# Layer mixing sparse attention, S5, convolution, gates, and a Strassen-style feed-forward

A Trainium2 kernel in Tile, and a series of changes to it. Each change is traced through the code, then its result is given.

The kernel normalises 1024 tokens and mixes three branches (sparse attention, an S5 state-space scan and a short convolution) through gates. It then runs a feed-forward network whose large products are formed from seven block products. TensorE mostly multiplies operands that `split` cuts into a high and a low float32r part; ScalarE and VectorE evacuate PSUM, and GpSimd takes some elementwise work. Most of SBUF is handed out as 44 pages and 14 half pages by tag, PSUM as four single banks and two double ones, and intermediate rows spill to DRAM tiles such as `spill_a`. Python generators interleave the phases, so the order in which lines are traced decides which writer each reader depends on. Semaphores are generated from those dependencies.

## The inputs

The reference program's inputs, by name, type and shape:

~~~text
x: float32 [1, 1024, 1024]
mix_norm_g: float32 [1, 1024]
w_in: float32 [1, 1024, 6424]
ssm_lam_re: float32 [1, 32, 64]
ssm_lam_im: float32 [1, 32, 64]
ssm_b_re: float32 [1, 32, 64, 16]
ssm_b_im: float32 [1, 32, 64, 16]
ssm_c_re: float32 [1, 32, 16, 64]
ssm_c_im: float32 [1, 32, 16, 64]
ssm_d: float32 [1, 512]
ssm_log_dt: float32 [1, 32]
ssm_w_glu: float32 [1, 512, 2048]
conv_w: float32 [1, 3, 512]
conv_w_out: float32 [1, 512, 1024]
q_norm_g: float32 [1, 64]
k_norm_g: float32 [1, 3, 64]
cmp_pe: float32 [1, 2, 32, 64]
cmp_w1: float32 [1, 2, 2048, 256]
cmp_w2: float32 [1, 2, 256, 64]
nsa_w_o: float32 [1, 512, 1024]
w_out: float32 [1, 1024, 1024]
ffn_norm_g: float32 [1, 1024]
ffn_w_gate_up: float32 [1, 1024, 5632]
ffn_w_down: float32 [1, 2816, 1024]
~~~

## The kernel

This version passes the check below. Parts that the changes do not touch are left out, as marked.

~~~python
from contextlib import ExitStack
import concourse.bass as bass
import concourse.tile as tile
from concourse import mybir
from concourse._compat import with_exitstack
from concourse.masks import make_identity
F32 = mybir.dt.float32
F32R = mybir.dt.float32r
I32 = mybir.dt.int32
AF = mybir.ActivationFunctionType
OP = mybir.AluOpType
AX = mybir.AxisListType
P = 128
S = 1024
D = 1024
NT = S // P
KD = D // P
HALF = 512
EPS = 1e-6
BIG = 1e30
C_U, C_B, C_C, C_X, C_Q = 0, 512, 1024, 1536, 2048
C_KC, C_VC, C_KS, C_VS, C_KW, C_VW, C_NG, C_MG = 2560, 2688, 2816, 2944, 3072, 3200, 3328, 3352
D_FF = 2816
NF = D_FF // P
R_CW, R_LR, R_PE, R_LI, R_QG, R_KG, R_DT = 16, 28, 44, 76, 92, 93, 96
N_ROWS = 112
class Trunk:
    def __init__(self, ctx, tc, ins, out):
        self.ctx, self.tc, self.nc = ctx, tc, tc.nc
        self.i, self.out = ins, out
        self.pool = ctx.enter_context(tc.tile_pool(name="pages", bufs=1))
        self.psum = ctx.enter_context(tc.tile_pool(name="psum", bufs=1, space=bass.MemoryType.PSUM))
        self.dram = ctx.enter_context(tc.tile_pool(name="spill", bufs=1, space=bass.MemoryType.DRAM))
    N_PAGES = 44
    N_HALF = 14
    def page(self, name, dt=F32):
        return self.pool.tile([P, 1024], dt, tag="pg", name=name, bufs=self.N_PAGES)
    def half(self, name, dt=F32):
        return self.pool.tile([P, 512], dt, tag="hp", name=name, bufs=self.N_HALF)
    def const(self, name, shape, dt=F32):
        return self.pool.tile(shape, dt, tag=name, name=name, bufs=1)
    def acc(self, name="acc"):
        return self.psum.tile([P, 512], F32, tag="bank", name=name, bufs=4)
    def wide(self, name="wide"):
        return self.psum.tile([P, 1024], F32, tag="wide", name=name, bufs=2)
    def split(self, hi, lo, src):
        self.nc.scalar.activation(hi, src, AF.Copy)
        self.nc.vector.tensor_tensor(lo, src, hi.bitcast(F32), op=OP.subtract)
    def split_scaled(self, hi, lo, src, g):
        self.nc.scalar.activation(hi, src, AF.Identity, scale=g)
        self.nc.vector.scalar_tensor_tensor(lo, src, g, hi.bitcast(F32), op0=OP.mult, op1=OP.subtract)
    def stream(self, specs):
        self.specs, self.raw, self.parts = list(specs), {}, {}
        self.at = 0
        for n in range(self.AHEAD):
            self._fetch(n)
    AHEAD = 2
    LOOK = 1
    def _fetch(self, n):
        if n >= len(self.specs) or n in self.raw:
            return
        t = self.page("raw")
        for dst, src in self.specs[n](t):
            self.nc.sync.dma_start(dst, src)
        self.raw[n] = t[:, :self.specs[n].used]
# ... lines 66 to 76 left out
    def weights(self, key=None):
        n = self.at
        assert self.specs[n].key == key, (n, self.specs[n].key, key)
        for m in range(self.LOOK + 1):
            self._split(n + m)
        self.at += 1
        r = self.parts[n]
        self.parts[n] = None
        return r
    def cols(self, w, k0, nk, c0, nc_, key=None):
        def f(t):
            return [(t[:, :nk * nc_].rearrange("p (k c) -> p k c", k=nk),
                     w[k0 * P:(k0 + nk) * P, c0:c0 + nc_].rearrange("(k p) c -> p k c", p=P))]
        f.used, f.key = nk * nc_, key
        return f
    def prod(self, out, w, m, ks, start=True, stop=True):
        hi, lo = w
        mh, ml = m
# ... lines 95 to 102 left out
    def run(self, g):
        for _ in g:
            pass
    def fill(self, n):
        if self.filler is None:
            return
        for _ in range(n):
            try:
                next(self.filler)
            except StopIteration:
                self.filler = None
                return
    filler = None
    def drain(self):
        if self.filler is not None:
            self.run(self.filler)
            self.filler = None
# ... lines 120 to 158 left out
    def masks(self):
# ... lines 160 to 172 left out
        nc.vector.tensor_scalar(self.hide, ic, 0.0, -BIG, op0=OP.is_gt, op1=OP.mult)
    def norm_row(self, x, ss, act=0):
        nc = self.nc
        nc.scalar.activation(ss, ss, AF.Sqrt, bias=self.eps, scale=1.0 / D)
        nc.vector.reciprocal(ss, ss)
        xn = self.page("xn")
        if act:
            nc.scalar.activation(xn, x, AF.Copy, scale=ss)
        else:
            nc.vector.tensor_scalar(xn, x, ss, None, op0=OP.mult)
        return xn
    def square_sum(self, x, ss_col):
        self.nc.scalar.activation(self.page("junk"), x, AF.Square, accum_out=ss_col)
    def load_x(self, t):
        x = self.page("x")
        self.nc.sync.dma_start(x, self.i["x"][0, t * P:(t + 1) * P, :])
        return x
    def h_block(self, t, xn):
        nc = self.nc
        s = slice(t * P, (t + 1) * P)
        banks = [self.acc() for _ in range(4)]
        cut = lambda k: banks[k % 4][:, k // 4 * P:k // 4 * P + P]
        for k in range(KD):
            nc.tensor.transpose(cut(k), xn[:, k * P:(k + 1) * P], self.ident)
        for k in range(KD):
            self.split_scaled(self.hh[k][:, s], self.hl[k][:, s], cut(k), self.gn[:, k:k + 1])
    def kv_rows(self):
# ... lines 200 to 205 left out
        W = [self.weights() for _ in range(5)]
        A, B = (W[0], W[2]), (W[1], W[3], W[4])
        for t in range(NT):
# ... lines 209 to 219 left out
            v = ps.rearrange("p (b c) -> p b c", b=2)
            kr = self.kraw[t // 4][:, t % 4]
            nc.scalar.activation(kr.rearrange("p (b c) -> p b c", b=2), v[:, :, 0:128], AF.Copy)
            nc.vector.tensor_copy(self.G[:, t], ps[:, 768:792])
            for br in range(2):
                vv = v[:, br, 128:256].rearrange("p (g d) -> p g d", g=2)
                dst = self.V[br][t // 4][:, t % 4]
                nc.scalar.activation(dst[:, :, 0:64], vv, AF.Copy)
                nc.vector.tensor_tensor(dst[:, :, 64:128], vv, dst[:, :, 0:64].bitcast(F32), op=OP.subtract)
            sq = self.half("sq")
            nc.vector.tensor_tensor(sq[:, :256], kr, kr, op=OP.mult)
            nc.vector.tensor_reduce(self.ssk[:, t], sq[:, :256].rearrange("p (n d) -> p n d", d=64), axis=AX.X, op=OP.add)
            if t > 4:
                next(self.side, None)
    def rstd(self, ss):
        self.nc.scalar.activation(ss, ss, AF.Sqrt, bias=self.eps[:ss.shape[0]], scale=1.0 / 64)
        self.nc.vector.reciprocal(ss, ss)
    def k_stacks(self, h):
        nc = self.nc
        if h == 0:
            self.KS = [[(self.page("kh", F32R), self.page("kl", F32R)) for _ in range(2)] for _ in range(2)]
        t4 = slice(4 * h, 4 * h + 4)
        self.rstd(self.ssk[:, t4])
        kr = self.kraw[h].rearrange("p t (n d) -> p (t n) d", d=64)
        rs = self.ssk[:, t4].rearrange("p t n -> p (t n)")
        kd = self.page("kd").rearrange("p (n d) -> p n d", d=64)
        for half in range(2):
            n = slice(half * 8, half * 8 + 8)
            nc.vector.tensor_tensor(kd[:, n], kr[:, n], rs[:, n, None].to_broadcast([P, 8, 64]), op=OP.mult)
        s = slice(h * HALF, h * HALF + HALF)
        for br in range(2):
            ps = self.acc()
            for j in range(4):
                n = j * 4 + br * 2
                nc.tensor.transpose(ps[:, j * P:(j + 1) * P], kd[:, n:n + 2].rearrange("p n d -> p (n d)"), self.ident)
            for kv in range(2):
                own, other = (slice(r * 64, r * 64 + 64) for r in (kv, 1 - kv))
                g = self.par[own, R_KG + 1 + br:R_KG + 2 + br]
                hi, lo = (x[:, s] for x in self.KS[br][kv])
                self.split_scaled(hi[own], lo[own], ps[own], g)
                nc.scalar.activation(hi[other], hi[own].bitcast(F32), AF.Copy)
                nc.vector.tensor_copy(lo[other], lo[own].bitcast(F32))
            self.fill(16)
    def q_rows(self):
        nc = self.nc
        W = [self.weights() for _ in range(4)]
        self.q, self.ssq = [], self.const("ssq", [P, NT, 8])
        for t in range(NT):
            ps = self.acc()
            tok = slice(t * P, (t + 1) * P)
            yield from self.prod(ps, (lambda k: self.hh[k][:, tok], lambda k: self.hl[k][:, tok]),
                                 (lambda k: W[k // 2][0][:, (k % 2) * 512:(k % 2) * 512 + 512],
                                  lambda k: W[k // 2][1][:, (k % 2) * 512:(k % 2) * 512 + 512]), range(KD))
            q = self.half("q")
            nc.scalar.activation(q, ps, AF.Copy)
            sq = self.half("sq")
            nc.vector.tensor_tensor(sq, q, q, op=OP.mult)
            nc.vector.tensor_reduce(self.ssq[:, t], sq.rearrange("p (n d) -> p n d", d=64), axis=AX.X, op=OP.add)
            self.q.append(q)
            for _ in range(2):
                next(self.side, None)
    def block(self, w, m, ks, evac):
        wh = lambda k: w[0][:, k * P:(k + 1) * P]
        wl = lambda k: w[1][:, k * P:(k + 1) * P]
        for half in range(2):
            s = slice(half * HALF, half * HALF + HALF)
            ps = self.acc()
            yield from self.prod(ps, (wh, wl), (lambda k: m[0][k][:, s], lambda k: m[1][k][:, s]), ks)
            evac(half, s, ps)
    def cmp_rows(self, half):
# ... lines 290 to 294 left out
        for which in range(2):
            A = self.cA[which]
# ... lines 297 to 381 left out
    def gate_values(self):
        nc = self.nc
        g = self.G.rearrange("p t c -> p (t c)")
        nc.scalar.activation(g, g, AF.Tanh, scale=0.5)
        nc.vector.tensor_scalar(g, g, 0.5, 0.5, op0=OP.mult, op1=OP.add)
# ... lines 387 to 430 left out
    def cmp_flip(self, pc):
# ... lines 432 to 437 left out
        for h in range(4):
            r = slice(h * 32, h * 32 + 32)
            for z in range(2):
                self.nc.sync.dma_start(self.pc[z][r, :, h].bitcast(F32), parts[z][r].bitcast(F32).rearrange("p (k q) -> p k q", k=2))
    def cmp_out(self, kv):
        for z in range(2):
            self.nc.tensor.matmul(self.o, self.VC[:, kv], self.pc[z][:, kv].rearrange("p h q -> p (h q)"), start=z == 0,
                                  stop=False, skip_group_check=True)
    def scores(self, t, kv, pair, br):
        nc = self.nc
        nb = t + 1 if br == 0 else min(t + 1, 5)
# ... lines 449 to 481 left out
        yield True
    def scale(self, unit=None):
        while self.unscaled and (unit is None or any(x[0] == unit for x in self.unscaled)):
            _, p, r = self.unscaled.pop(0)
            self.nc.scalar.activation(p, p, AF.Copy, scale=r)
            if unit is None:
                return
    def small(self):
        return self.pool.tile([P, 8], F32, tag="small", name="small", bufs=6)
# ... lines 491 to 524 left out
    def pace(self, n):
        self.credit += n * self.FR[self.t]
        self.fill(int(self.credit))
        self.credit -= int(self.credit)
    def o_out(self, t, kv, ob):
        nc = self.nc
        tmp = self.half("otmp")
# ... lines 532 to 540 left out
    def attention(self):
        self.spill_o = [self.dram.tile([P, 1024], F32, tag=f"so{a}", name=f"so{a}") for a in range(4)]
# ... lines 543 to 548 left out
        DEEP = 2
        def ahead(n):
            if n < len(units) and units[n][0] not in seen:
                seen.add(units[n][0])
                pcs[units[n][0]] = self.cmp_scores(units[n][0])
            for m in range(n + 1):
                if m < len(units) and next(gens[m], None):
                    self.pace(4)
                    return
# ... lines 558 to 561 left out
        for n, u in enumerate(units):
# ... lines 563 to 577 left out
            for c in range(0, unit[2], 2):
# ... lines 579 to 582 left out
                if c == 0 and (pair, br) == (0, 0):
                    self.cmp_out(kv)
            while todo:
                ahead(n + DEEP)
                todo -= 1
        self.flush()
    FR = (1.2, 0.8, 0.6, 0.52, 0.46, 0.44, 0.43, 0.42)
    def gates(self):
        nc = self.nc
        self.spill_g = [[self.dram.tile([P, 1024], F32, tag=f"sg{b}_{d}", name=f"sg{b}_{d}") for d in range(KD)]
                        for b in range(3)]
        for b in range(3):
            for d in range(KD):
                w = self.weights("g")
                def evac(half, s, ps):
                    o = self.half("tg")
                    nc.scalar.activation(o, ps, AF.Tanh, scale=0.5)
                    nc.sync.dma_start(self.spill_g[b][d][:, s], o)
                yield from self.block(w, (self.hh, self.hl), range(KD), evac)
    def u_block(self, q, beside=None):
        nc = self.nc
        ut = self.page("ut").rearrange("p (j n) -> p j n", j=8)
        def evac(half, s, ps):
            nc.scalar.activation(ut[:, :, half * 64:half * 64 + 64], ps.rearrange("p (n j) -> p j n", j=8), AF.Copy)
            if beside:
                beside()
        yield from self.block(self.weights(), (self.hh, self.hl), range(KD), evac)
        spill = self.dram.tile([P, 8, P], F32, tag=f"su{q}", name=f"su{q}")
        nc.sync.dma_start(spill, ut)
        self.U[q] = U = self.page("UT").rearrange("p (g n) -> p g n", g=8)
        nc.sync.dma_start(U, spill.rearrange("(g h) j n -> (h j) g n", g=8))
    def u_blocks(self):
        self.tab, self.U = {}, {}
        def ahead():
            yield from self.s5_phases()
            yield from self.s5_tables(0, self.tab)
        steps = ahead()
        def beside():
            for _ in range(11):
                next(steps, None)
        for q in range(3):
            yield from self.u_block(q, beside)
        self.run(steps)
    def conv_rows(self):
        nc = self.nc
        self.cv, self.gp, self.gn_at, last = [], {}, 0, None
        for c in range(4):
# ... lines 630 to 633 left out
            def evac_c(half, s, ps):
                nc.scalar.activation(cb[:, s], ps, AF.Copy)
            def evac_x(half, s, ps):
                nc.scalar.activation(z[:, s], ps, AF.Copy)
                if half == 0:
                    return
                w = [self.par[:, R_CW + k * 4 + c:R_CW + k * 4 + c + 1] for k in range(3)]
                nc.gpsimd.tensor_tensor(z, z, cb, op=OP.mult)
                nc.scalar.activation(cy, z, AF.Copy, scale=w[2])
                nc.vector.scalar_tensor_tensor(cy[:, 1:], z[:, :1023], w[1], cy[:, 1:], op0=OP.mult, op1=OP.add)
                nc.vector.scalar_tensor_tensor(cy[:, 2:], z[:, :1022], w[0], cy[:, 2:], op0=OP.mult, op1=OP.add)
            def evac_b(half, s, ps):
                nc.scalar.activation(cv[:, s], ps, AF.Copy)
                if half:
                    nc.gpsimd.tensor_tensor(cv, cv, cy, op=OP.mult)
# ... lines 649 to 653 left out
        self.cv.append(self.halves(last))
    def cmul(self, eng, o, a, b, t, conj=False):
        (orr, oi), (ar, ai), (br, bi) = o, a, b
        eng.tensor_tensor(t[0], ar, br, op=OP.mult)
        eng.tensor_tensor(t[1], ai, bi, op=OP.mult)
        eng.tensor_tensor(orr, t[0], t[1], op=OP.subtract)
        eng.tensor_tensor(t[0], ar, bi, op=OP.mult)
        eng.tensor_tensor(t[1], ai, br, op=OP.mult)
        eng.tensor_tensor(oi, t[0], t[1], op=OP.add)
    def unit(self, eng, z, t):
        eng.tensor_tensor(t[0], z[0], z[0], op=OP.mult)
        eng.tensor_tensor(t[1], z[1], z[1], op=OP.mult)
        eng.tensor_tensor(t[0], t[0], t[1], op=OP.add)
        eng.tensor_scalar(t[0], t[0], -0.5, 1.5, op0=OP.mult, op1=OP.add)
        eng.tensor_tensor(z[0], z[0], t[0], op=OP.mult)
        eng.tensor_tensor(z[1], z[1], t[0], op=OP.mult)
    def s5_setup(self):
        nc, i = self.nc, self.i
        v = nc.vector
        N = 16
# ... lines 674 to 730 left out
        LP = self.LP
# ... lines 732 to 796 left out
    def turn(self, ep, n, A, et):
        m, k = 1 << n, A.stop - A.start
        w = [self.W[c][:, n, A, None].to_broadcast([P, k, m]) for c in range(2)]
        return self.cmul_steps([x[:, :, m:2 * m] for x in ep], [x[:, :, 0:m] for x in ep], w,
                               [x[:, :k * m].rearrange("p (a m) -> p a m", a=k) for x in et])
    def cmul_steps(self, o, a, b, t):
        v = self.nc.vector
        (orr, oi), (ar, ai), (br, bi) = o, a, b
        for out, x, y, op in ((t[0], ar, br, OP.mult), (t[1], ai, bi, OP.mult), (orr, t[0], t[1], OP.subtract),
                              (t[0], ar, bi, OP.mult), (t[1], ai, br, OP.mult), (oi, t[0], t[1], OP.add)):
            v.tensor_tensor(out, x, y, op=op)
            yield
    def s5_phases(self):
        v = self.nc.vector
        self.e32 = self.page("e32").rearrange("p (c a n) -> p c a n", c=2, a=16)
        e = (self.e32[:, 0], self.e32[:, 1])
        v.memset(e[0][:, :, 0:1], 1.0)
        v.memset(e[1][:, :, 0:1], 0.0)
        et = self.page("et")
        for n in range(5):
            yield from self.turn(e, n, slice(0, 16), (et[:, :512], et[:, 512:]))
    def s5_tables(self, q, out):
        nc = self.nc
        v = nc.vector
        A = slice(4 * q, 4 * q + 4)
# ... lines 822 to 829 left out
        def powers(out, base, k0, neg):
# ... lines 831 to 849 left out
            yield
        yield from powers(cr, self.Cc, 0, True)
        bp = self.page("bp").rearrange("p (c a h k) -> p c a h k", c=2, a=4, k=8)
        yield from powers([bp[:, c].rearrange("p a h k -> p a k h") for c in range(2)], self.Bb, 1, False)
        ep = self.page("ep").rearrange("p (c a n) -> p c a n", c=2, a=4)
        v.tensor_copy(ep[:, :, :, 0:32], self.e32[:, :, A])
        yield
        for n in (5, 6):
            yield from self.turn((ep[:, 0], ep[:, 1]), n, A, t)
        out[q] = bp, cr, bb, ep
    def s5_carry(self, cr):
        cp = self.page("cp").rearrange("p (a g c) -> p a g c", a=4, g=2)
        for c in range(2):
            for g in range(2):
                self.nc.sync.dma_start(cp[c * 64:(c + 1) * 64, :, g].rearrange("p a (d h) -> p a d h", h=16),
                                       cr[c][g * 64:g * 64 + 64, :, 0:8])
        return cp
    def s5_kernel(self, q, cr, bb):
        nc = self.nc
        M = self.page("M").rearrange("p (a g c) -> p a g c", a=4, g=2)
        ps = self.acc()
        for a in range(4):
            for c in range(2):
                nc.tensor.matmul(ps[:32, a * P:(a + 1) * P], bb[:, c, a].rearrange("p g h -> p (g h)"),
                                 cr[c][:, a, 1:9].rearrange("p d h -> p (d h)"), start=c == 0, stop=c == 1)
        kz = self.page("kz")[:32, :960].rearrange("p (a c) -> p a c", a=4)
        nc.gpsimd.memset(kz[:, :, 128:240], 0.0)
        nc.scalar.activation(kz[:, :, 0:128], ps[:32].rearrange("p (a c) -> p a c", a=4), AF.Copy)
        dd = self.half("dd")[:32, :64].rearrange("p (a h) -> p a h", a=4)
        nc.vector.tensor_tensor(dd, self.eye2[:, None, :].to_broadcast([32, 4, 16]),
                                self.dT[:, 4 * q:4 * q + 4, None].to_broadcast([32, 4, 16]), op=OP.mult)
        nc.vector.tensor_tensor(kz[:, :, 112:128], kz[:, :, 112:128], dd, op=OP.add)
        for g in range(2):
            for a in range(4):
                x = kz[g * 16:(g + 1) * 16, a]
                nc.sync.dma_start(M[:, a, g], bass.AP(x.tensor, x.offset, [list(x.ap[0]), [16, 8], [1, P]]))
        self.fill(self.F5)
        return M
    def s5_inputs(self, q, bp):
        nc = self.nc
        B = self.page("Bm").rearrange("p (a g c s) -> p a g c s", a=4, g=2, c=2)
        ps = self.wide()
        for j in range(4):
            for c in range(2):
                nc.tensor.transpose(ps[:, (j * 2 + c) * P:(j * 2 + c + 1) * P],
                                    bp[:, c, j].rearrange("p h k -> p (h k)"), self.ident)
        for c in range(2):
            nc.scalar.activation(B[:, :, :, c], ps.rearrange("p (j c g s) -> p c j g s", j=4, c=2, g=2)[:, c], AF.Copy)
        self.fill(2 * self.F5)
        return B
    def s5_scan(self, q, U, B, ep):
        nc = self.nc
        v = nc.vector
        V = self.page("V5").rearrange("p (c a n) -> p c a n", c=2, a=4)
        ps = self.wide()
        for j in range(8):
            nc.tensor.matmul(ps[:, j * P:(j + 1) * P], B[:, j // 2, j % 2].rearrange("p c s -> p (c s)"), U[:, j],
                             start=True, stop=True)
        pv = ps.rearrange("p (a g n) -> p g a n", a=4, g=2)
        for g in range(2):
            for c in range(2):
                o = V[g * 64:(g + 1) * 64, c]
                if c:
                    nc.scalar.activation(o, pv[c * 64:(c + 1) * 64, g], AF.Copy)
                else:
                    nc.vector.tensor_copy(o, pv[c * 64:(c + 1) * 64, g])
        self.fill(2 * self.F5)
        f = lambda x: x.rearrange("p a n -> p (a n)")
        vr, vi, ec, es = f(V[:, 0]), f(V[:, 1]), f(ep[:, 0]), f(ep[:, 1])
# ... lines 919 to 935 left out
        X = self.page("X5").rearrange("p (a g n) -> p a g n", a=4, g=2)
# ... lines 937 to 949 left out
    def s5_out(self, q, U, M, X, cp):
        nc = self.nc
        Y = self.page("YN")
# ... lines 953 to 965 left out
        self.spill_y = spill = self.dram.tile([P, 8, P], F32, tag=f"sy{q}", name=f"sy{q}")
        nc.sync.dma_start(spill, Y.rearrange("p (g n) -> p g n", g=8))
    def s5_back(self):
        nc, spill = self.nc, self.spill_y
        yT = self.page("yT").rearrange("p (t n) -> p t n", t=8)
        back = spill.rearrange("(t h) g n -> t g h n", t=8)
        for t in range(8):
            nc.sync.dma_start(yT[:, t], back[7 - t])
        self.last = yT
    def s5_parts(self):
        hi, lo = self.page("mhi", F32R), self.page("mlo", F32R)
        cut = lambda x: x.rearrange("p (n t) -> p n t", t=8)
        self.split(cut(hi), cut(lo), self.last.rearrange("p t n -> p n t"))
        self.yT.append((hi, lo))
    F5, F5S = 8, 16
    F5B, due = 3.5, 0.0
    def beat(self):
        self.due += self.F5B
        self.fill(int(self.due))
        self.due -= int(self.due)
    def s5(self):
        self.yT = []
        tab = self.tab
        for q in range(4):
            bp, cr, bb, ep = tab.pop(q)
            M = self.s5_kernel(q, cr, bb)
            cp = self.s5_carry(cr)
            U = self.U[q]
            B = self.s5_inputs(q, bp)
# ... lines 995 to 997 left out
            X = self.s5_scan(q, U, B, ep)
# ... lines 999 to 1010 left out
    def halves(self, x):
        hi = self.page("mhi", F32R)
        lo = self.page("mlo", F32R)
        self.split(hi, lo, x)
        return hi, lo
    def gate_fetch(self, n):
        if n == self.gn_at < 3 * KD:
            self.gn_at += 1
            self.gp[n] = t = self.page("gp")
            self.nc.sync.dma_start(t, self.spill_g[(n // KD + 1) % 3][n % KD])
    def gate_page(self, b, d):
        n = (b - 1) % 3 * KD + d
        for m in range(n, n + 3):
            self.gate_fetch(m)
        return self.gp.pop(n)
    def mix_plain(self, branch, src, first, beside=None):
        nc = self.nc
        m = list(zip(*src))
# ... lines 1029 to 1074 left out
    OUT = (1, 2, 5, 6, 3, 7, 4)
# ... lines 1076 to 1094 left out
    def out_fetch(self, i):
        if i == 0:
            self.right = []
        w, r = self.i["w_out"][0], []
        for z in range(2):
            t = self.page("wo")
            self.nc.sync.dma_start(t, w[(2 * i + z) * P:(2 * i + z + 1) * P, :])
            r += [t[:, :512], t[:, 512:]]
        self.right.append(r)
    def out_start(self):
        self.out_seq = [(p, i) for p in self.OUT for i in range(4)]
        self.out_parts = {}
        for n in range(4):
            self.out_right(n)
# ... lines 1109 to 1122 left out
    def out_rows(self):
# ... lines 1124 to 1126 left out
        self.spill_x = self.dram.tile([S, D], F32, tag="sx", name="sx")
        up = self.ffn_up()
        seq, parts = self.out_seq, {}
        def load(t):
            x2[t] = self.page("x2")
            nc.sync.dma_start(x2[t], self.i["x"][0, t * P:(t + 1) * P, :])
        def split(n):
            if n >= len(seq) or n in parts:
                return
            p, i = seq[n]
            if n not in self.out_parts:
                self.out_right(n)
            r = self.left[i]
            if p in (1, 2):
                t = r.pop(p)
            else:
                t = self.page("lp", F32R)
                self.split(t[:, :512], t[:, 512:], r["src"].pop(p))
            parts[n] = t, self.out_parts.pop(n)
        def mm(ps, n, t):
            p, i = seq[n]
            act, w = parts[n]
            for j, (x, y) in enumerate(((0, 0), (0, 1), (1, 0))):
                nc.tensor.matmul(ps, act[:, x * 512 + t * P:x * 512 + (t + 1) * P], w[:, y * 512:y * 512 + 512],
                                 start=i == 0 and j == 0 and p in (1, 5, 2), stop=i == 3 and j == 2,
                                 skip_group_check=True)
        def into(t, c, ps):
            o = x2[t][:, c * 512:c * 512 + 512]
            v.scalar_tensor_tensor(o, ps, 0.5, o, op0=OP.mult, op1=OP.add)
        def row(t, act, dve=False):
            if dve:
                v.tensor_tensor_reduce(self.page("junk"), x2[t], x2[t], scale=1.0, scalar=0.0, op0=OP.mult, op1=OP.add,
                                       accum_out=ss[:, t:t + 1])
            else:
                self.square_sum(x2[t], ss[:, t:t + 1])
            xn[t] = self.norm_row(x2[t], ss[:, t:t + 1], act)
            nc.sync.dma_start(self.spill_x[t * P:(t + 1) * P, :], x2[t])
            del x2[t]
        INTO = {1: ((0, 0),), 2: ((0, 0),), 5: ((1, 1),), 6: ((0, 1),), 3: ((0, 1),), 7: ((1, 1),), 4: ((1, 0),)}
        for t in range(4):
            load(t)
        first = [self.acc() for _ in range(4)]
        second = None
        for n, (p, i) in enumerate(seq[:-4]):
# ... lines 1171 to 1179 left out
            for t in range(4):
                ps = (first if p in (1, 6, 7) else second)[t]
                mm(ps, n, t)
                if i == 3:
# ... lines 1184 to 1186 left out
            if p == 7 and i < 2:
                row(2 * i, 0)
                row(2 * i + 1, 0)
            if p == 7 and i == 0:
                next(up)
        n0 = len(seq) - 4
        for n in range(n0, n0 + 4):
# ... lines 1194 to 1196 left out
        for t in range(4):
            for n in range(n0, n0 + 4):
                mm(first[t], n, t)
            into(4 + t, 0, first[t])
            if t == 0:
                q += self.quadrants(half0, 4)
            elif t == 1:
                self.operand_b("11", q[:4])
                next(up)
            elif t == 2:
                self.operand_b("21", q[4:])
            if t:
                row(3 + t, t % 2, True)
        row(7, 0, True)
        parts.clear()
        next(up)
        half1 = [xn.pop(4 + j) for j in range(4)]
        b11, b21 = q[:4], q[4:]
        t1 = self.quadrants(half1, 0, b11)
        self.operand_b("T1", t1)
        next(up)
        b22 = self.quadrants(half1, 4)
        t2 = self.difference(v, b22, t1)
        self.operand_b("T2", t2)
        next(up)
        t3 = self.difference(v, t2, b11)
        self.operand_b("T3", t3)
        next(up)
        t4 = self.difference(v, b21, t2)
        self.operand_b("T4", t4)
        next(up)
        self.operand_b("22", b22)
        self.run(up)
    def quadrants(self, xs, k0, less=None):
        nc = self.nc
        r = []
        for k in range(k0, k0 + 4):
            if k % 2 == 0:
                page, two = self.page("bq"), self.wide()
            b = two[:, (k % 2) * 512:(k % 2) * 512 + 512]
            for j in range(4):
                nc.tensor.transpose(b[:, j * P:(j + 1) * P], xs[j][:, k * P:(k + 1) * P], self.ident)
            o = page[:, (k % 2) * 512:(k % 2) * 512 + 512]
            g = self.gn[:, 8 + k:9 + k]
            if less:
                nc.vector.scalar_tensor_tensor(o, b, g, less[k - k0], op0=OP.mult, op1=OP.subtract)
            else:
                nc.scalar.activation(o, b, AF.Identity, scale=g)
            r.append(o)
        return r
    def difference(self, eng, a, b):
        r = []
        for k in range(4):
            if k % 2 == 0:
                page = self.page("df")
            o = page[:, (k % 2) * 512:(k % 2) * 512 + 512]
            eng.tensor_tensor(o, a[k], b[k], op=OP.subtract)
            r.append(o)
        return r
    def operand_b(self, name, src):
        r = []
        for x in src:
            p = self.page("B", F32R)
            self.split(p[:, :512], p[:, 512:], x)
            r.append(p)
        self.B[name] = r
    ORDER = (1, 5, 2, 6, 7, 4, 3)
    RIGHT = {1: "11", 2: "21", 3: "22", 4: "T4", 5: "T1", 6: "T2", 7: "T3"}
    def ffn_up(self):
        nc = self.nc
        v = nc.vector
        gu = self.i["ffn_w_gate_up"][0]
        self.spill_a = {p: self.dram.tile([D_FF // 2, HALF], F32, tag=f"sa{p}", name=f"sa{p}") for p in self.ORDER}
        N = 3
        flat = [(i, z, p) for i in range(N) for p in (1, 2) for z in range(2)]
        flat += [(i, z, p) for i in range(N) for p in self.ORDER[1:] if p != 2 for z in range(2)]
        flat += [(i, z, p) for i in range(N, NF // 2) for z in range(2) for p in self.ORDER]
        groups = [(i, z, 0) for i in range(N) for z in range(2)]
        groups += [(i, z, 1) for i in range(1, NF // 2) for z in range(2)]
        raw, sums, ops, st = {}, {}, {}, {}
        def fetch(n):
            if n < len(groups):
                i, z, _ = groups[n]
                r = []
                for a in range(2):
                    t = self.page("raw")
                    c0 = z * D_FF + 2 * i * P
                    nc.sync.dma_start(t.rearrange("p (k c) -> p k c", k=4),
                                      gu[4 * a * P:4 * (a + 1) * P, c0:c0 + 256].rearrange("(k p) c -> p k c", p=P))
                    r.append(t.rearrange("p (k f c) -> p k f c", k=4, f=2))
                raw[groups[n]] = r
        def operand(n):
            if n >= len(flat) or flat[n] in ops:
                return
            i, z, p = flat[n]
            g = i, z, int(i >= N or i > 0 and p not in (1, 2))
            if g[2] == 0 and p == 2 and i < N - 2:
                fetch(groups.index(g) + 4)
            elif p == 5:
                fetch(max(groups.index(g) + 2, 2 * N + z))
            lo, hi = raw[g]
            a11, a21, a12, a22 = lo[:, :, 0], lo[:, :, 1], hi[:, :, 0], hi[:, :, 1]
            cut = lambda x: x.rearrange("p (k c) -> p k c", k=4)
            if p in (1, 2, 4):
                src = {1: a11, 2: a12, 4: a22}[p]
            else:
                src = cut(self.half("S"))
                x, y, op = {5: (a21, a22, OP.add), 6: (sums.get((i, z, 5)), a11, OP.subtract),
                            7: (a11, a21, OP.subtract), 3: (a12, sums.get((i, z, 6)), OP.subtract)}[p]
                v.tensor_tensor(src, x, y, op=op)
                if p in (5, 6):
                    sums[i, z, p] = src
            t = self.page("A", F32R)
            self.split(cut(t[:, :512]), cut(t[:, 512:]), src)
            ops[flat[n]] = t
        def finish(i, z, c, src, half, row):
            if z == 0:
                nc.scalar.activation(c, src, AF.Silu)
                st["sg", i, half, row] = c
                return
            s = st["sg", i, half, row]
            v.tensor_tensor(s, src, s, op=OP.mult)
            p = {(0, 0): 1, (0, 1): 2, (1, 1): 4}.get((half, row))
            if p:
                nc.sync.dma_start(self.spill_a[p][i * P:(i + 1) * P], s)
        def left(i):
            a11, a12, a21, a22 = (st.pop(("sg", i, half, row)) for half in range(2) for row in range(2))
            e = nc.gpsimd
            for p, o, x, y, op in ((5, a22, a21, a22, OP.add), (7, a21, a11, a21, OP.subtract),
                                   (6, a11, a22, a11, OP.subtract), (3, a12, a12, a11, OP.subtract)):
                e.tensor_tensor(o, x, y, op=op)
                nc.sync.dma_start(self.spill_a[p][i * P:(i + 1) * P], o)
            for row in range(2):
                st.pop(("sgp", i, row))
        def place(i, z, half, row):
            if z:
                return self.half("c")
            k = ("sgp", i, row)
            if k not in st:
                st[k] = self.page("sg")
            return st[k][:, half * HALF:half * HALF + HALF]
        for n in range(4):
            fetch(n)
        yield
        for n in range(5):
            operand(n)
        yield
        for n, (i, z, p) in enumerate(flat):
            if n in (5, 7, 9, 12, 14):
                yield
            if n == len(flat) - 5:
                self.down = self.ffn_down()
                next(self.down)
            for m in range(n, n + 4):
                operand(m)
            g = st.setdefault((i, z), {})
            if p == 1:
                g["X"], g["p1"] = self.acc(), self.half("p1")
            elif p == 5:
                w = self.wide()
                g["W"], g["Z"] = w[:, :512], w[:, 512:]
            elif p == 6:
                g["Y"] = self.acc()
            ps = g[{1: "X", 2: "X", 5: "W", 3: "W", 7: "Z", 4: "Z", 6: "Y"}[p]]
            A = ops[flat[n]]
            ops[flat[n]] = True
            B = self.B[self.RIGHT[p]]
            for k in range(4):
                s = slice(k * P, (k + 1) * P)
                s2 = slice(512 + k * P, 512 + (k + 1) * P)
                b = B[k]
                for j, (x, y) in enumerate(((A[:, s], b[:, :512]), (A[:, s], b[:, 512:]), (A[:, s2], b[:, :512]))):
                    nc.tensor.matmul(ps, x, y, start=p in (1, 5, 6, 7) and k + j == 0, stop=k == 3 and j == 2,
                                     skip_group_check=True)
            if p == 1:
                nc.scalar.activation(g["p1"], ps, AF.Copy)
            elif p == 2:
                finish(i, z, None if z else place(i, z, 0, 0), ps, 0, 0)
            elif p == 6:
                g["U2"] = self.half("U2")
# ... lines 1377 to 1394 left out
    DOWN = (1, 5, 6, 3, 7, 2, 4)
    INTO = {1: (0, 0), 5: (1, 1), 6: (0, 1), 3: (0, 1), 7: (1, 1), 2: (0, 0), 4: (1, 0)}
    def ffn_down(self):
        nc = self.nc
        dn = self.i["ffn_w_down"][0]
        NI = NF // 2
        seq = [(p, i) for p in self.DOWN for i in range(NI)]
        raw, parts, page = {}, {}, {}
        def load(i, r, cs):
            if (i, r) not in page:
                page[i, r] = self.page("wd")
            nc.sync.dma_start(page[i, r][:, cs], dn[(2 * i + r) * P:(2 * i + r + 1) * P, cs])
# ... lines 1407 to 1415 left out
        def right(p, i):
            x, y = page[i, 0], page.get((i, 1))
            return {1: x[:, :HALF], 5: x[:, :HALF], 6: x[:, :HALF], 7: x[:, HALF:],
                    3: y and y[:, HALF:], 2: y and y[:, :HALF], 4: y and y[:, :HALF]}[p]
        def follow(p, i):
            if p in (1, 5, 6, 2):
                x, y = page[i, 0], page.get((i, 1))
                b11, b12 = x[:, :HALF], x[:, HALF:]
                o, a, b = {1: lambda: (b11, b12, b11), 5: lambda: (b11, y[:, HALF:], b11),
                           6: lambda: (b12, y[:, HALF:], b12), 2: lambda: (y[:, :HALF], y[:, :HALF], b11)}[p]()
                nc.vector.tensor_tensor(o, a, b, op=OP.subtract)
        def split(n):
            if n < len(seq) and n not in parts:
                fetch(n)
                t, w = self.page("act", F32R), self.page("wdp", F32R)
                self.split(t[:, :512], t[:, 512:], raw[n])
                self.split(w[:, :512], w[:, 512:], right(*seq[n]))
                raw[n] = None
                parts[n] = t, w
                follow(*seq[n])
                for m in range(n + 1, n + 6):
                    fetch(m)
        split(0)
        yield
        first = [self.acc() for _ in range(4)]
        second = None
        x2, held = {}, {}
        for n, (p, i) in enumerate(seq):
            chain = p in (1, 6, 7, 4)
# ... lines 1445 to 1449 left out
            if p in (6, 3) and i >= NI - 5 and i < NI - 1:
                h, t = int(p == 3), i - NI + 5
                x2[h, t] = x = self.page("x2")
                nc.sync.dma_start(x, self.spill_x[(h * 4 + t) * P:(h * 4 + t + 1) * P, :])
            if p in (7, 2) and i >= NI - 5 and i < NI - 1:
                h, c = self.INTO[p]
                t = i - NI + 5
                o = x2[h, t][:, c * 512:c * 512 + 512]
                nc.vector.tensor_tensor(o, o, held[p, t], op=OP.add)
            for m in range(n, n + 3):
                split(m)
            act, w = parts.pop(n)
            for t in range(4):
                ps = (first if chain else second)[t]
                for j, (x, y) in enumerate(((0, 0), (0, 1), (1, 0))):
                    nc.tensor.matmul(ps, act[:, x * 512 + t * P:x * 512 + (t + 1) * P], w[:, y * 512:y * 512 + 512],
                                     start=i == 0 and j == 0 and p in (1, 5, 2), stop=i == NI - 1 and j == 2,
                                     skip_group_check=True)
                if i < NI - 1:
                    continue
                h, c = self.INTO[p]
                if p in (1, 5):
                    if t % 2 == 0:
                        two = self.page("held")
                    held[{1: 2, 5: 7}[p], t] = o = two[:, t % 2 * 512:t % 2 * 512 + 512]
                    nc.scalar.activation(o, ps, AF.Copy)
                    continue
                cs = slice(c * 512, c * 512 + 512)
                o = x2[h, t][:, cs]
                nc.vector.tensor_tensor(o, o, ps, op=OP.add)
                if p in (3, 7, 2, 4):
                    nc.sync.dma_start(self.out[0, (h * 4 + t) * P:(h * 4 + t + 1) * P, cs], o)
    def weight_list(self):
# ... lines 1483 to 1486 left out
        L = [ks[0], kw[0], ks[1], kw[1], kw[2]]
# ... lines 1488 to 1500 left out
        def glu(d):
            def f(t):
                v = t.rearrange("p (z k c) -> p z k c", z=2, k=4)
                return [(v[:, z], gl[:, z * D + d * P:z * D + d * P + P].rearrange("(k p) c -> p k c", p=P))
                        for z in range(2)]
            f.used, f.key = 1024, None
            return f
# ... lines 1508 to 1533 left out
    def norm(t):
        k.square_sum(xs[t], ss[:, t:t + 1])
        return k.norm_row(xs[t], ss[:, t:t + 1])
# ... lines 1537 to 1580 left out
        def split(d):
            if 1 <= d < 5:
                raw.append(k.page("oraw"))
                nc.sync.dma_start(raw[-1], k.spill_o[d - 1])
            if d >= 4:
                o.append(k.halves(raw[d - 4]))
# ... lines 1587 to 1597 left out
_INS = ['x', 'mix_norm_g', 'w_in', 'ssm_lam_re', 'ssm_lam_im', 'ssm_b_re', 'ssm_b_im', 'ssm_c_re', 'ssm_c_im',
        'ssm_d', 'ssm_log_dt', 'ssm_w_glu', 'conv_w', 'conv_w_out', 'q_norm_g', 'k_norm_g', 'cmp_pe', 'cmp_w1',
        'cmp_w2', 'nsa_w_o', 'w_out', 'ffn_norm_g', 'ffn_w_gate_up', 'ffn_w_down']
def kernel(**inputs):
# ... lines 1602 to 1606 left out
    for name in _INS:
        a = np.ascontiguousarray(inputs[name])
        arrays[f"in_{name}_dram"] = a
        args[name] = nc.dram_tensor(f"in_{name}_dram", a.shape, mybir.dt.from_np(a.dtype), kind="ExternalInput").ap()
    out = nc.dram_tensor("out_0_dram", (1, S, D), F32, kind="ExternalOutput").ap()
# ... lines 1612 to 1616 left out
~~~

## The check

Each version is built for the chip and then run in the instruction-level simulator with its race detector on. The run must end, and the outputs must be finite and agree with the reference within bounds. A version can fail by a data race (a PSUM bank conflict among them), a semaphore race, a deadlock, NaN or inf, wrong values, a read of memory that it has not written, or a refusal by the build. The simulator fills memory that was never written with NaN and refuses most reads of bytes that still belong to an earlier tile. Tile gives a tile its slot at its first write; tiles of one tag take their slots in the order in which the code first writes them, while other ready work may be reordered; a deadlock over slots is found when the kernel is built.

## Change 1, to the kernel above

~~~diff
--- before.py
+++ after.py
@@ -1267,7 +1267,7 @@
         v = nc.vector
         gu = self.i["ffn_w_gate_up"][0]
         self.spill_a = {p: self.dram.tile([D_FF // 2, HALF], F32, tag=f"sa{p}", name=f"sa{p}") for p in self.ORDER}
-        N = 3
+        N, self.late = 3, []
         flat = [(i, z, p) for i in range(N) for p in (1, 2) for z in range(2)]
         flat += [(i, z, p) for i in range(N) for p in self.ORDER[1:] if p != 2 for z in range(2)]
         flat += [(i, z, p) for i in range(N, NF // 2) for z in range(2) for p in self.ORDER]
@@ -1318,14 +1318,20 @@
             v.tensor_tensor(s, src, s, op=OP.mult)
             p = {(0, 0): 1, (0, 1): 2, (1, 1): 4}.get((half, row))
             if p:
-                nc.sync.dma_start(self.spill_a[p][i * P:(i + 1) * P], s)
+                spill(p, i, s)
+        def spill(p, i, s):
+            d = self.spill_a[p][i * P:(i + 1) * P]
+            if i == NF // 2 - 1:
+                self.late.append((d, s))
+            else:
+                nc.sync.dma_start(d, s)
         def left(i):
             a11, a12, a21, a22 = (st.pop(("sg", i, half, row)) for half in range(2) for row in range(2))
             e = nc.gpsimd
             for p, o, x, y, op in ((5, a22, a21, a22, OP.add), (7, a21, a11, a21, OP.subtract),
                                    (6, a11, a22, a11, OP.subtract), (3, a12, a12, a11, OP.subtract)):
                 e.tensor_tensor(o, x, y, op=op)
-                nc.sync.dma_start(self.spill_a[p][i * P:(i + 1) * P], o)
+                spill(p, i, o)
             for row in range(2):
                 st.pop(("sgp", i, row))
         def place(i, z, half, row):
@@ -1456,6 +1462,9 @@
                 t = i - NI + 5
                 o = x2[h, t][:, c * 512:c * 512 + 512]
                 nc.vector.tensor_tensor(o, o, held[p, t], op=OP.add)
+            if n == 4:
+                for d, o in self.late:
+                    nc.sync.dma_start(d, o)
             for m in range(n, n + 3):
                 split(m)
             act, w = parts.pop(n)
~~~

The change collects the stores of the last block of `spill_a` rows, from both `finish` and `left`, in `self.late`, and issues them in `ffn_down` at `n == 4`. Two things are to be checked: whether every tile kept in `self.late` still holds its own product when its store is issued, and whether each store comes before the `fetch` that reads those rows of `spill_a`.

`finish` multiplies in place, so for block 10 the entries it adds to `self.late` for products 1, 2 and 4 are the very tiles that `left` takes as a11, a12 and a22. `left` writes its own results into them: `(5, a22, a21, a22, OP.add)`, then product 6 into a11 and product 3 into a12. Those three entries would store another product's values.

That fault is not the first one met. `seq` begins with product 1, so `seq[10]` is block 10 of `spill_a[1]`. Trip n splits up to n + 2, and each split fetches five entries further. Trip 3 therefore reaches `split(5)`, whose `for m in range(n + 1, n + 6)` ends with `fetch(10)`. The stores stand under `if n == 4:`, one trip later.

The read thus has no earlier writer to depend on. It takes 128 rows of 512 elements that nothing has written, which the simulator holds as NaN.

Verdict: it produces NaN or inf.

Result: the version produced NaN or inf.

~~~text
NonfiniteError: sa1_10374 has 65536 nan elements, 100%
~~~

## Change 2, to the kernel above

~~~diff
--- before.py
+++ after.py
@@ -879,10 +879,9 @@
         nc.vector.tensor_tensor(dd, self.eye2[:, None, :].to_broadcast([32, 4, 16]),
                                 self.dT[:, 4 * q:4 * q + 4, None].to_broadcast([32, 4, 16]), op=OP.mult)
         nc.vector.tensor_tensor(kz[:, :, 112:128], kz[:, :, 112:128], dd, op=OP.add)
-        for g in range(2):
-            for a in range(4):
-                x = kz[g * 16:(g + 1) * 16, a]
-                nc.sync.dma_start(M[:, a, g], bass.AP(x.tensor, x.offset, [list(x.ap[0]), [16, 8], [1, P]]))
+        for k in range(8):
+            for g in range(2):
+                nc.sync.dma_start(M[k * 16:(k + 1) * 16, :, g], kz[g * 16:(g + 1) * 16, :, k * 16:k * 16 + P])
         self.fill(self.F5)
         return M
     def s5_inputs(self, q, bp):
@@ -892,7 +891,7 @@
         for j in range(4):
             for c in range(2):
                 nc.tensor.transpose(ps[:, (j * 2 + c) * P:(j * 2 + c + 1) * P],
-                                    bp[:, c, j].rearrange("p h k -> p (h k)"), self.ident)
+                                    bp[:, c, j].rearrange("p k h -> p (k h)"), self.ident)
         for c in range(2):
             nc.scalar.activation(B[:, :, :, c], ps.rearrange("p (j c g s) -> p c j g s", j=4, c=2, g=2)[:, c], AF.Copy)
         self.fill(2 * self.F5)
~~~

The change fills `M` with sixteen DMAs of 16-partition blocks cut from `kz`, and renames the axes in the `rearrange` of `bp` in `s5_inputs`. Two things are to be checked: whether the partition order of `M` equals that of `U`, which is loaded as `(h j)`, and whether the new `rearrange` gives the rows of `B` that same order.

`U` is loaded by `spill.rearrange("(g h) j n -> (h j) g n", g=8)`, so its partition 8h + j holds channel h at step j. The new loop writes `M[k * 16:(k + 1) * 16, :, g]` from rows h of `kz` shifted by 16k, so partition 16k + h of `M` holds channel h with the window for step k. The two orders agree only where 8h + k = 16k + h, that is 7h = 15k: partitions 0 and 127.

In `s5_inputs`, `bp[:, c, j]` has axes of 16 channels and 8 steps, in that order. `rearrange("p k h -> p (k h)")` names the first axis k and the second h, but it moves nothing. The rows of `B` stay 8h + k and still match `U`.

`M` and `U` go together to `s5_out`, and a TensorE product sums over partitions. With 126 of 128 rows paired with another channel or step, the local kernel and the `dd` term inside `kz` act on the wrong inputs, so the S5 output has wrong values.

Verdict: it gives wrong values.

Result: the version gave wrong values.

~~~text
output 0 (1, 1024, 1024): relative error 9.426e-02 (under 2e-2 is asked for); farthest at (0, 0, 196): -67.16886901855469 for -8.790594100952148
~~~

## Change 3, to the kernel above

~~~diff
--- before.py
+++ after.py
@@ -1224,7 +1224,6 @@
         next(up)
         t4 = self.difference(v, b21, t2)
         self.operand_b("T4", t4)
-        next(up)
         self.operand_b("22", b22)
         self.run(up)
     def quadrants(self, xs, k0, less=None):
@@ -1267,7 +1266,7 @@
         v = nc.vector
         gu = self.i["ffn_w_gate_up"][0]
         self.spill_a = {p: self.dram.tile([D_FF // 2, HALF], F32, tag=f"sa{p}", name=f"sa{p}") for p in self.ORDER}
-        N = 3
+        N, self.late = 3, []
         flat = [(i, z, p) for i in range(N) for p in (1, 2) for z in range(2)]
         flat += [(i, z, p) for i in range(N) for p in self.ORDER[1:] if p != 2 for z in range(2)]
         flat += [(i, z, p) for i in range(N, NF // 2) for z in range(2) for p in self.ORDER]
@@ -1325,7 +1324,11 @@
             for p, o, x, y, op in ((5, a22, a21, a22, OP.add), (7, a21, a11, a21, OP.subtract),
                                    (6, a11, a22, a11, OP.subtract), (3, a12, a12, a11, OP.subtract)):
                 e.tensor_tensor(o, x, y, op=op)
-                nc.sync.dma_start(self.spill_a[p][i * P:(i + 1) * P], o)
+                d = self.spill_a[p][i * P:(i + 1) * P]
+                if i == NF // 2 - 1:
+                    self.late.append((d, o))
+                else:
+                    nc.sync.dma_start(d, o)
             for row in range(2):
                 st.pop(("sgp", i, row))
         def place(i, z, half, row):
@@ -1342,7 +1345,7 @@
             operand(n)
         yield
         for n, (i, z, p) in enumerate(flat):
-            if n in (5, 7, 9, 12, 14):
+            if n in (5, 7, 9, 12):
                 yield
             if n == len(flat) - 5:
                 self.down = self.ffn_down()
@@ -1456,6 +1459,9 @@
                 t = i - NI + 5
                 o = x2[h, t][:, c * 512:c * 512 + 512]
                 nc.vector.tensor_tensor(o, o, held[p, t], op=OP.add)
+            if n == 4:
+                for d, o in self.late:
+                    nc.sync.dma_start(d, o)
             for m in range(n, n + 3):
                 split(m)
             act, w = parts.pop(n)
~~~

The change removes one hand-over between `out_rows` and `ffn_up`, and defers the last block's four stores in `left` to `n == 4` of `ffn_down`. Two things are to be checked: whether each entry of `self.B` exists before `ffn_up` reads it under the remaining `yield` points, and whether every store in `self.late` is issued before `fetch` reads its rows of `spill_a`.

`ffn_up` now yields six times: twice before its loop and at n = 5, 7, 9 and 12. The printed `next(up)` calls are also six: at `p == 7`, at `t == 1`, after `parts.clear()`, and after "T1", "T2" and "T3". Trips 0 to 4 start at the third call, when "11" and "21" are stored. `flat[0]` to `flat[11]` hold only products 1 and 2, which read those two. Trip 12 begins products 5, 6, 7, 4 and 3, which read "T1", "T2", "T3", "T4" and "22"; all five are stored before `self.run(up)`.

`left` defers only products 5, 7, 6 and 3, whose results end in four distinct tiles: a22, a21, a11 and a12. Products 1, 2 and 4 are still stored in `finish`. In `seq` the deferred block 10 sits at positions 21, 32, 43 and 54. Trip n fetches up to n + 7, so position 21 is first fetched in trip 14. The stores of trip 4 come earlier, and each fetch depends on its store. The deferred tiles hold two "sg" pages until then; with at most 22 "wd" pages, three "act" and "wdp" pairs and six fetched entries, `ffn_down` fits in the other 42, and `ffn_up` frees its own pages without these stores. While `operand_b("22", b22)` writes its pages, three operands of `ffn_up` are held, 12 to 14, as many as before the change, 14 to 16.

Verdict: it passes the check.

Result: the version passed the check.

## Change 4, on top of change 3

~~~diff
--- before.py
+++ after.py
@@ -1153,12 +1153,8 @@
         def into(t, c, ps):
             o = x2[t][:, c * 512:c * 512 + 512]
             v.scalar_tensor_tensor(o, ps, 0.5, o, op0=OP.mult, op1=OP.add)
-        def row(t, act, dve=False):
-            if dve:
-                v.tensor_tensor_reduce(self.page("junk"), x2[t], x2[t], scale=1.0, scalar=0.0, op0=OP.mult, op1=OP.add,
-                                       accum_out=ss[:, t:t + 1])
-            else:
-                self.square_sum(x2[t], ss[:, t:t + 1])
+        def row(t, act):
+            self.square_sum(x2[t], ss[:, t:t + 1])
             xn[t] = self.norm_row(x2[t], ss[:, t:t + 1], act)
             nc.sync.dma_start(self.spill_x[t * P:(t + 1) * P, :], x2[t])
             del x2[t]
@@ -1206,8 +1202,8 @@
             elif t == 2:
                 self.operand_b("21", q[4:])
             if t:
-                row(3 + t, t % 2, True)
-        row(7, 0, True)
+                row(3 + t, t % 2)
+        row(7, 0)
         parts.clear()
         next(up)
         half1 = [xn.pop(4 + j) for j in range(4)]
@@ -1459,7 +1455,7 @@
                 t = i - NI + 5
                 o = x2[h, t][:, c * 512:c * 512 + 512]
                 nc.vector.tensor_tensor(o, o, held[p, t], op=OP.add)
-            if n == 4:
+            if n == 8:
                 for d, o in self.late:
                     nc.sync.dma_start(d, o)
             for m in range(n, n + 3):
~~~

The change computes every sum of squares in `row` with `square_sum` on ScalarE, and issues the `self.late` stores at `n == 8`. Two things are to be checked: whether each column of `ss` holds its full sum when `norm_row` reads it, and whether the pages in `self.late` can stay occupied until `n == 8` while all earlier page writes still find slots.

`row` calls `square_sum`, one `AF.Square` activation over all 1024 columns of `x2[t]` with `accum_out=ss_col`. The Trainium skill, in "ScalarE activation tables: per-element evaluation and per-set limits", says the accumulator adds the results along the free dimension. Each t has its own column of `ss`, and the `AF.Sqrt` in `norm_row` reads that column, so the tracked read-after-write makes it wait. For rows 4 to 7 `into(4 + t, 0, first[t])` precedes `row`. The "junk" page is one per row, as in the version it starts from.

The four deferred tiles fill two "sg" pages, which leaves 42 of 44. Through trip 8 `ffn_down` has at most 22 "wd" pages, three "act" and "wdp" pairs, and six fetched entries not yet split: 34 even at a page each. "held" and "x2" come later. The other pages of `ffn_up` are released by matmuls, splits, elementwise sums and differences, and earlier stores, none of which needs a deferred store, so no circle forms. Trip 7 fetches up to position 14, while the first deferred rows are position 21, so the stores come first.

Verdict: it passes the check.

Result: the version passed the check.

## Change 5, to the kernel above

~~~diff
--- before.py
+++ after.py
@@ -242,24 +242,24 @@
         self.rstd(self.ssk[:, t4])
         kr = self.kraw[h].rearrange("p t (n d) -> p (t n) d", d=64)
         rs = self.ssk[:, t4].rearrange("p t n -> p (t n)")
-        kd = self.page("kd").rearrange("p (n d) -> p n d", d=64)
+        kd = []
         for half in range(2):
-            n = slice(half * 8, half * 8 + 8)
-            nc.vector.tensor_tensor(kd[:, n], kr[:, n], rs[:, n, None].to_broadcast([P, 8, 64]), op=OP.mult)
-        s = slice(h * HALF, h * HALF + HALF)
+            o = self.page("kd").rearrange("p (n r d) -> p n r d", r=2, d=64)
+            for r in range(2):
+                nc.vector.tensor_tensor(o[:, :, r], kr[:, half * 8:half * 8 + 8],
+                                        rs[:, half * 8:half * 8 + 8, None].to_broadcast([P, 8, 64]), op=OP.mult)
+            kd.append(o)
         for br in range(2):
-            ps = self.acc()
-            for j in range(4):
-                n = j * 4 + br * 2
-                nc.tensor.transpose(ps[:, j * P:(j + 1) * P], kd[:, n:n + 2].rearrange("p n d -> p (n d)"), self.ident)
             for kv in range(2):
-                own, other = (slice(r * 64, r * 64 + 64) for r in (kv, 1 - kv))
-                g = self.par[own, R_KG + 1 + br:R_KG + 2 + br]
-                hi, lo = (x[:, s] for x in self.KS[br][kv])
-                self.split_scaled(hi[own], lo[own], ps[own], g)
-                nc.scalar.activation(hi[other], hi[own].bitcast(F32), AF.Copy)
-                nc.vector.tensor_copy(lo[other], lo[own].bitcast(F32))
-            self.fill(16)
+                ps = self.acc()
+                for j in range(4):
+                    n = j * 4 + br * 2 + kv
+                    src = kd[n // 8][:, n % 8].rearrange("p r d -> p (r d)")
+                    nc.tensor.transpose(ps[:, j * P:(j + 1) * P], src, self.ident)
+                hi, lo = self.KS[br][kv]
+                s = slice(h * HALF, h * HALF + HALF)
+                self.split_scaled(hi[:, s], lo[:, s], ps, self.par[:, R_KG + 1 + br:R_KG + 2 + br])
+                self.fill(8)
     def q_rows(self):
         nc = self.nc
         W = [self.weights() for _ in range(4)]
@@ -610,7 +610,9 @@
         spill = self.dram.tile([P, 8, P], F32, tag=f"su{q}", name=f"su{q}")
         nc.sync.dma_start(spill, ut)
         self.U[q] = U = self.page("UT").rearrange("p (g n) -> p g n", g=8)
-        nc.sync.dma_start(U, spill.rearrange("(g h) j n -> (h j) g n", g=8))
+        back = spill.rearrange("(g h) j n -> j h g n", g=8)
+        for k in range(8):
+            nc.sync.dma_start(U[k * 16:(k + 1) * 16], back[7 - k])
     def u_blocks(self):
         self.tab, self.U = {}, {}
         def ahead():
~~~

The change writes each normalised key head twice into `kd`, so that one transpose fills both partition halves of `KS`, and loads `U` with eight DMAs. Two things are to be checked: whether each transpose selects the right head and meets the matching `par` gain on all 128 partitions, and whether the partition order of `U` agrees with the rows of `M` and `B`.

Each `kd` page now holds eight heads as `(n r d)`, with both r copies equal. The transpose takes `n = j * 4 + br * 2 + kv` from `kd[n // 8][:, n % 8]`, so partitions 0 to 63 and 64 to 127 both receive head n. The replaced code took the same head on its `own` half. The gain is the same column `R_KG + 1 + br` of `par`, now read on all 128 rows. What decides lies at the second place.

`back[7 - k]` goes to `U[k * 16:(k + 1) * 16]`, so partition 16k + h of `U` holds channel h at step 7 - k. `M` is still filled from `[list(x.ap[0]), [16, 8], [1, P]]`, which puts channel h and step k at partition 8h + k, and `B` keeps `"p h k -> p (h k)"`.

A row would agree where 16(7 - j) + h = 8h + j, that is 112 - 17j = 7h. Then j is 0 or 7, which gives h = 16 or h = -1, both outside 0 to 15. The matmul in `s5_scan` sums `B` against `U` over partitions, so all 128 rows meet a wrong input. The `M` term has the same mismatch, and the S5 values are wrong.

Verdict: it gives wrong values.

Result: the version gave wrong values.

~~~text
output 0 (1, 1024, 1024): relative error 9.447e-02 (under 2e-2 is asked for); farthest at (0, 0, 830): 22.489334106445312 for 95.54102325439453
~~~
